# A change to a kernel

A Trainium2 kernel in Tile. Each change is traced through the code before it is run; then its result is given, and at the end why.

## The inputs

From the reference program:

~~~python
D_MODEL = 1024
BATCH = 1
SEQ = 128
DEPTH = 1
DEC_BATCH = 1
DEC_SEQ = 1024
PAST_LEN = 128
GRID_W = 64
GLA_HEADS = 4
GLA_DK = D_MODEL // 16
GLA_DV = D_MODEL // 8
GLA_LOWRANK = 16
GLA_GATE_NORM = 16.0
HGRN_HEADS = 4
HGRN_EXPAND = D_MODEL // 8
HGRN_DV = D_MODEL // 8
GLA_KW = GLA_HEADS * GLA_DK
GLA_VW = GLA_HEADS * GLA_DV
HGRN_KW = HGRN_HEADS * HGRN_EXPAND
HGRN_VW = HGRN_HEADS * HGRN_DV
IN_SIZES = (GLA_KW, GLA_KW, GLA_VW, GLA_VW, 2 * GLA_LOWRANK, HGRN_KW, 2 * HGRN_KW, HGRN_VW, HGRN_VW)
IN_WIDTH = GLA_KW * 2 + GLA_VW * 2 + 2 * GLA_LOWRANK + HGRN_KW * 3 + HGRN_VW * 2
FFN_HIDDEN = ((8 * D_MODEL // 3 + 127) // 128) * 128
CONV_W = 3
CHUNK = 16
EPS = 1e-6
kernel_name = 'hybrid_gla_hgrn2_diffusion_step'
_drawn_inputs = setup_inputs
def setup_inputs(seed: int = 0) -> dict:
    key = jax.random.key(seed)
    ks = jax.random.split(key, 24)
    n = lambda i, shape: jax.random.normal(ks[i], shape, jnp.float32)
    return {
        'x_prompt': n(0, (BATCH, SEQ, D_MODEL)),
        'x_sample': n(1, (DEC_BATCH, DEC_SEQ, D_MODEL)),
        'state_gla': 0.5 * n(2, (DEC_BATCH, DEPTH, 2, GLA_HEADS, GLA_DK, GLA_DV)),
        'state_hgrn': 0.5 * n(3, (DEC_BATCH, DEPTH, 2, HGRN_HEADS, HGRN_EXPAND, HGRN_DV)),
        'c': n(4, (DEC_BATCH, D_MODEL)),
        'c_ctx': n(5, (D_MODEL,)),
        'w_ada': 0.5 * D_MODEL ** -0.5 * n(6, (DEPTH, D_MODEL, 6 * D_MODEL)),
        'b_ada': 0.02 * n(7, (DEPTH, 6 * D_MODEL)),
        'norm1': 1.0 + 0.02 * n(8, (DEPTH, D_MODEL)),
        'norm2': 1.0 + 0.02 * n(9, (DEPTH, D_MODEL)),
        'w_in': D_MODEL ** -0.5 * n(10, (DEPTH, D_MODEL, IN_WIDTH)),
        'w_gla_up': GLA_LOWRANK ** -0.5 * n(11, (DEPTH, 2, GLA_LOWRANK, GLA_KW)),
        'b_gla': 0.1 * n(12, (DEPTH, 2, GLA_KW)),
        'hgrn_lb': 0.5 * n(13, (DEPTH + 1, 2, HGRN_KW)),
        'gla_norm': 1.0 + 0.02 * n(14, (DEPTH, GLA_DV)),
        'hgrn_norm': 1.0 + 0.02 * n(15, (DEPTH, HGRN_DV)),
        'w_out': D_MODEL ** -0.5 * n(16, (DEPTH, D_MODEL, D_MODEL)),
        'w_ffn_up': D_MODEL ** -0.5 * n(17, (DEPTH, D_MODEL, 2 * FFN_HIDDEN)),
        'ffn_conv': (CONV_W * CONV_W) ** -0.5 * n(18, (DEPTH, CONV_W, CONV_W, 2 * FFN_HIDDEN)),
        'b_ffn_conv': 0.02 * n(19, (DEPTH, 2 * FFN_HIDDEN)),
        'w_ffn_down': FFN_HIDDEN ** -0.5 * n(20, (DEPTH, FFN_HIDDEN, D_MODEL)),
        'final_norm': 1.0 + 0.02 * n(21, (D_MODEL,)),
    }
def setup_inputs(seed=0):
    import zlib
    import numpy as np
    out = dict(_drawn_inputs(seed))
    spreads = {}
    factors = {'state_gla': 8.0,
     'state_hgrn': 7.513,
     'norm2': 8.0,
     'gla_norm': 8.0,
     'hgrn_norm': 8.0,
     'b_ffn_conv': 8.0,
     'final_norm': 2.749}
    for name, (base, spread) in spreads.items():
        noise = np.random.default_rng([zlib.crc32(name.encode()), seed]).standard_normal(out[name].shape)
        drawn = base * np.exp(spread * noise) if base else spread * noise
        out[name] = __import__('jax').numpy.asarray(drawn.astype(out[name].dtype))
    for name, factor in factors.items():
        out[name] = (out[name] * factor).astype(out[name].dtype)
    return out
~~~

## The kernel

This version passes the check below. Parts that the changes do not touch are left out, as marked.

~~~python
from contextlib import ExitStack, nullcontext
from itertools import chain
import concourse.bass as bass
import concourse.tile as tile
from concourse import mybir
from concourse._compat import with_exitstack
F32 = mybir.dt.float32
F32R = mybir.dt.float32r
BF16 = mybir.dt.bfloat16
U8 = mybir.dt.uint8
AF = mybir.ActivationFunctionType
ALU = mybir.AluOpType
PSUM = bass.MemoryType.PSUM
DRAM = bass.MemoryType.DRAM
P = 128
# ... lines 16 to 19 left out
KT = 8
BL = 384
# ... lines 22 to 28 left out
NROW = 16
# ... lines 30 to 40 left out
def kernel_body(ctx: ExitStack, tc: tile.TileContext, ins, outs, stop=None):
    nc = tc.nc
    y_prompt, y_sample, new_gla, new_hgrn = outs
    def pool(stack, name, bufs, space=None, side=None):
        kw = {} if space is None else {"space": space}
        if side is not None:
# ... lines 47 to 49 left out
    anchor = {}
    def after(key):
        return tc.issue_after(anchor[key].ins) if key in anchor else nullcontext()
# ... lines 53 to 62 left out
    ident = const.tile([P, P], F32, name="ident")
    mhalf = const.tile([P, 1], F32, name="mhalf")
    nc.gpsimd.memset(mhalf, -0.5)
    one_c = const.tile([P, 1], F32, name="one_c")
    nc.gpsimd.memset(one_c, 1.0)
# ... lines 68 to 86 left out
    def load_w(srcs, shape, eng, high=nc.scalar):
# ... lines 88 to 96 left out
        if isinstance(srcs, (list, tuple)):
            n = shape[-1] // len(srcs)
            for i, src in enumerate(srcs):
# ... lines 100 to 110 left out
    def split_w_out(f):
        for i, t in enumerate(load_w(w_out[f * P : (f + 1) * P, :], [D], nc.gpsimd)):
            nc.gpsimd.dma_start(scr_wo[f][:, i, :], t.bitcast(F32))
    def reload_w_out(f):
# ... lines 115 to 118 left out
        for i, t in enumerate((hi, lo)):
# ... lines 120 to 183 left out
    lo_t, hi_t, lo_f, hi_f = slice(0, 512), slice(512, NS), slice(0, 512), slice(512, D)
    def row(c, fs):
        return w_down[c * P : (c + 1) * P, fs]
    PRODUCTS = {
        1: lambda j: (scr_g[2 * j][:, lo_t], row(2 * j, lo_f)),
        2: lambda j: (scr_g[2 * j + 1][:, lo_t], row(2 * j + 1, lo_f)),
        3: lambda j: (scr_s[j][:, 3], row(2 * j + 1, hi_f)),
# ... lines 191 to 247 left out
    ps_x = pool(es_ps1, "ps_x", 1, PSUM)
    ps_a = pool(es_ps1, "ps_a", 1, PSUM)
    ps_o = pool(es_ps1, "ps_o", 2, PSUM)
    ps_mm = pool(es_ps1, "ps_mm", 2, PSUM)
    es_h = ExitStack()
    hp = pool(es_h, "h1", 48, side="right")
    es1 = ExitStack()
    pjp = pool(es1, "pj", 13)
    es0 = ExitStack()
    rowp = pool(es0, "rows", 1)
    wap_ = pool(es0, "wa", 12)
    xp = pool(es0, "x", 3)
    tp = pool(es0, "t", 7)
    crow = rowp.tile([16, P], F32, name="crow")
    nc.sync.dma_start(crow[0:8, :], ins["c_ctx"].rearrange("(k p) -> k p", p=P))
    nc.sync.dma_start(crow[8:16, :], ins["c"].rearrange("o (k p) -> (o k) p", p=P))
    nc.sync.dma_start(ident, ins["ident"])
    modr = {}
    def load_bias(gi, g):
        nc.vector.memset(modr[g], 0.0)
        t = modr[g][:, :]
        pitch = list(t.ap[0])[0]
        for v in range(2):
            dst = bass.AP(t.tensor, t.offset + v * pitch, [[32 * pitch, 4], [1, 512]])
            nc.scalar.dma_start(dst, ins["b_ada"][0, gi * 2048 : (gi + 1) * 2048].rearrange("(j n) -> j n", j=4))
    csil = rowp.tile([16, P], F32, name="csil")
    nc.scalar.activation(csil, crow, AF.Sigmoid)
    nc.vector.tensor_tensor(csil, csil, crow, op=ALU.mult)
    cT = mixc.tile([P, KT, 32], F32, name="cT")
    nc.vector.memset(cT, 0.0)
    pt = ps_x.tile([P, 512], F32, name="x", tag="x")
    nc.tensor.transpose(pt[:, 0:16], csil, ident[0:16, 0:16])
    nc.vector.tensor_copy(cT[:, :, 0:2], pt[:, 0:16].rearrange("p (v k) -> p k v", v=2))
    def ada_mm(ps, piece, kt, js):
        for i, j in enumerate(js):
            mm(
                ps[32 * j : 32 * j + 32, :],
                cT[:, kt, :],
                piece[:, i * 512 : (i + 1) * 512],
                start=(kt == 0),
                stop=(kt == KT - 1),
                skip_group_check=True,
            )
    modc = {}
# ... lines 292 to 301 stand in the diff
            nc.vector.tensor_copy(dst[:, 4 * jj : 4 * jj + 4, :], pt[:, :, 32 * j : 32 * j + 2])
    vrow = rowp.tile([P, P], F32, name="vrow")
    nc.vector.memset(vrow, 0.0)
    r = 0
    col = {}
    for nm, ap, n in (
        ("norm1", ins["norm1"].rearrange("o (k p) -> (o k) p", p=P), 8),
        ("norm2", ins["norm2"].rearrange("o (k p) -> (o k) p", p=P), 8),
        ("b_gla", ins["b_gla"].rearrange("o d (k p) -> (o d k) p", p=P), 4),
        ("lb", ins["hgrn_lb"].rearrange("l d (k p) -> (l d k) p", p=P), 16),
        ("gla_norm", ins["gla_norm"], 1),
        ("hgrn_norm", ins["hgrn_norm"], 1),
        ("conv_b", ins["b_ffn_conv"].rearrange("o (k p) -> (o k) p", p=P), 44),
    ):
        nc.scalar.dma_start(vrow[r : r + n, :], ap)
        col[nm] = r
        r += n
    vcol = const.tile([P, P], F32, name="vcol")
    x_in = {}
    def load_x(t):
        x_in[t] = (xp if t > 5 else wap_).tile([P, D], F32, name="xt", tag="xt" if t > 5 else "wa")
        nc.sync.dma_start(x_in[t], x_src(t))
    def rstd_of(sq_pool, x, tag, junk=None):
        if junk is None:
            junk = sq_pool.tile([P, D], BF16, name="junk", tag="junk" + tag, bufs=1)
        st = sq_pool.tile([P, 2], F32, name="st", tag="st" + tag, bufs=4)
        nc.scalar.activation(junk, x, AF.Square, accum_out=st[:, 0:1])
        nc.vector.tensor_scalar(st[:, 0:1], st[:, 0:1], 1.0 / D, EPS, op0=ALU.mult, op1=ALU.add)
        anchor["pow"] = nc.gpsimd.tensor_tensor(st[:, 1:2], st[:, 0:1], mhalf[:, 0:1], op=ALU.pow)
        return st
    def norm_x(t):
        st = rstd_of(tp, x_in[t], "p")
        nc.vector.tensor_scalar(x_in[t], x_in[t], st[:, 1:2], None, op0=ALU.mult)
    modA = [rowp.tile([2 * 32, 512], F32, name=f"modA{i}") for i in range(2)]
    for i in range(2):
        nc.vector.memset(modA[i], 0.0)
        t = modA[i][:, :]
        pitch = list(t.ap[0])[0]
        for v in range(2):
            dst = bass.AP(t.tensor, t.offset + v * pitch, [[32 * pitch, 2], [1, 512]])
            nc.scalar.dma_start(
                dst, ins["b_ada"][0, 0:2048].rearrange("(j h n) -> h j n", j=2, h=2)[i]
            )
    psA = []
    for i in range(2):
        ps = (ps_a, ps_mm)[i].tile([2 * 32, 512], F32, name="ada", tag=("ada", "mm")[i])
# ... lines 348 to 375 left out
    pt = ps_x.tile([P, 512], F32, name="x", tag="x")
    nc.tensor.transpose(pt[:, 0:P], vrow, ident)
    nc.vector.tensor_copy(vcol, pt[:, 0:P])
    s1 = [mixc.tile([P, 4, 2], F32, name=f"s1_{i}") for i in range(2)]
    b1 = [mixc.tile([P, 4, 2], F32, name=f"b1_{i}") for i in range(2)]
    def ada_first(i):
        nc.vector.tensor_tensor(modA[i], psA[i], modA[i], op=ALU.add)
        pt = ps_x.tile([P, 4, P], F32, name="x", tag="x")
        for q in range(4):
            nc.tensor.transpose(pt[:, q, 0:64], modA[i][:, q * P : (q + 1) * P], ident[0:64, 0:64])
        nc.vector.tensor_copy(b1[i], pt[:, :, 0:2])
        for v in range(2):
            nc.vector.scalar_tensor_tensor(
                s1[i][:, :, v],
                pt[:, :, 32 + v],
                one_c[:, 0:1],
                vcol[:, col["norm1"] + 4 * i : col["norm1"] + 4 * i + 4],
# ... lines 393 to 397 left out
    l0 = vcol[:, col["lb"] : col["lb"] + 8]
    l1 = vcol[:, col["lb"] + 8 : col["lb"] + 16]
# ... lines 400 to 409 left out
    def modulate(g, xns, s, b, hi, lo, psum, tpool, lo_eng, each=None, t_act=(), kts=range(KT)):
        for kt in kts:
            pool_, tag = psum[kt % len(psum)]
            pt = pool_.tile([P, BL], F32, name="x", tag=tag)
            for i in range(3):
                nc.tensor.transpose(pt[:, i * P : (i + 1) * P], xns[i][:, kt * P : (kt + 1) * P], ident)
            t = tpool.tile([P, BL], F32, name="tt", tag="tt")
            parts = [(0, BL, 1)] if g < 2 else [(0, 2 * P, 1), (2 * P, BL, 0)]
            for c0, c1, v in parts:
                if kt in t_act:
                    nc.scalar.activation(
                        t[:, c0:c1], pt[:, c0:c1], AF.Identity, scale=s(kt, v), bias=b(kt, v)
                    )
                    continue
                nc.vector.tensor_scalar(
                    t[:, c0:c1], pt[:, c0:c1], s(kt, v), b(kt, v), op0=ALU.mult, op1=ALU.add
# ... lines 426 to 430 left out
            if each is not None:
# ... lines 432 to 450 left out
    for g in (2, 1, 0):
# ... lines 452 to 457 left out
        def lr_part(kt, t):
# ... lines 459 to 462 left out
            while parts_lr:
                kt, t = parts_lr.pop()
                j = kt % 4
                with tc.issue_after(last.ins) if last is not None else nullcontext():
# ... lines 467 to 511 left out
    s2 = const.tile([P, KT, 2], F32, name="s2")
    b2 = const.tile([P, KT, 2], F32, name="b2")
# ... lines 514 to 524 left out
    BN = [slice(b * BL, (b + 1) * BL) for b in range(3)]
    ORDER = (2, 1, 0)
    T_ORDER = (6, 7, 8, 3, 4, 5, 0, 1, 2)
    def proj_d_steps(w, b, done):
# ... lines 529 to 531 left out
        for kt in range(KT):
            for a, h in ((hi, h1h), (hi, h1l), (lo, h1h)):
                anchor["fill"] = mm(ps, a[:, kt, :], h[kt][b], start=(n == 0), stop=(n == 23))
# ... lines 535 to 538 left out
    def proj_t_steps(w, t, done):
        ps = ps_mm.tile([P, 2 * P], F32, name="mm", tag="mm")
        ts_ = slice(t % 3 * P, (t % 3 + 1) * P)
        n = 0
        for kt in range(KT):
            hi, lo = w[kt // 4]
            for h, a in ((h1h, hi), (h1h, lo), (h1l, hi)):
                anchor["fill"] = mm(
# ... lines 547 to 567 left out
    def g_steps(into, norm_col):
        w = next_w()
        for b in range(3):
            def done(ps, b=b):
# ... lines 572 to 574 left out
                nc.vector.scalar_tensor_tensor(
                    g, ps, vcol[:, norm_col : norm_col + 1], g, op0=ALU.mult, op1=ALU.mult
# ... lines 577 to 582 left out
    groups = []
    for n in range(6):
# ... lines 585 to 592 left out
        groups.append(u)
    groups[0].q, groups[0].k = first_q, first_k
# ... lines 595 to 600 left out
    placed = []
# ... lines 602 to 605 left out
    }
    def behind(kind, n, at):
        if n < 5 or at not in BEHIND[kind]:
            return nullcontext()
        return tc.issue_after(placed[BEHIND[kind][at]].ins)
    def fill_steps():
        early = []
        for f in range(2):
            early.append(qp.tile([P, 2, BL], F32R, name="me", tag="Q"))
            nc.sync.dma_start(early[f].bitcast(F32), scr_merged[0][0][:, f])
        es_h.close()
        late = again["late"] = pool(ctx, "late", 1, side="right")
        mh7 = late.tile([P, 3, 2, BL], F32R, name="mh7", tag="mh7")
        conv_c.append(late.tile([P, 396], F32, name="convc"))
        gate1[1] = late.tile([P, D], F32, name="gate1_1", tag="gate")
        last_head.extend(mh7[:, b] for b in range(3))
        wop = again["wo"] = pool(es_wo, "wo", 1, side="right")
        mht = pool(es_t, "mht", 3, side="right")
        mhs = pool(es_t, "mhs", 1, side="right")
        evp = pool(es_t, "ev", 2, side="right")
        for g in "BC":
            modr[g] = rawp.tile([P, 512], F32, name="modr", tag="raw")
            nc.sync.dma_start(modr[g], scr_mod[g])
        def load_merged(b, p):
            if p < 3:
                t = mht.tile([P, 2, 2, BL], F32R, name="mh", tag="mh")
                nc.sync.dma_start(t.bitcast(F32), scr_merged[p][b])
            else:
                t = mhs.tile([P, 1, 2, BL], F32R, name="mh6", tag="mh6")
                nc.sync.dma_start(t.bitcast(F32), scr_merged[p][b][:, 0:1])
            for i in range(2 if p < 3 else 1):
                assert (2 * p + i, b) in merged_done
            return t
        assert pos["issued"] == pos["used"] + 2
        ws = dict(enumerate(pos["got"][pos["used"] : pos["used"] + 2]))
        pos["used"] += 2
        ms = [None, load_merged(0, 1), load_merged(0, 2)]
        wos = {f: wop.tile([P, 2, D], F32R, name="wo", tag=f"wo{f}") for f in (3, 5, 4, 6)}
        for f in (3, 5, 4):
            held = nc.sync.dma_start(wos[f].bitcast(F32), scr_wo[f])
        with tc.issue_after(held.ins):
            ws[2] = next_w()
# ... lines 648 to 660 stand in the diff
            nc.sync.dma_start(gate[:, j * 512 : (j + 1) * 512], scr_mod["B"][rr : rr + 1, :].to_broadcast([P, 512]))
        for b in range(2):
            if b == 1:
                ms = [load_merged(b, p) for p in range(4)]
            for i in range(3):
                t = 3 * b + i
                xs = flat(vp.tile([P, NTILE, P], F32, name="v", tag="v"))
                nc.sync.dma_start(xs[:, 0:D], x_src(t))
                ts_ = slice(i * P, (i + 1) * P)
                pss = {}
                order = {0: FIRST, 2: LAST}.get(t, IN_ORDER)
                first = {f for half, f in order if (half, f) == next(x for x in order if x[0] == half)}.pop()
                for half, f in order:
                    cs = slice(half * 512, (half + 1) * 512)
                    if f == first:
                        pss[half] = ps_mm.tile([P, 512], F32, name="mm", tag="mm")
                    ps = pss[half]
                    for n, (a, wi) in enumerate(((0, 0), (0, 1), (1, 0))):
# ... lines 679 to 687 stand in the diff
                        nc.vector.tensor_tensor(e, e, xs[:, cs], op=ALU.add)
                        nc.gpsimd.dma_start(scr_pre[t][:, cs], e)
                    yield 3 * 512
                if t == 0:
                    cv = ins["ffn_conv"].rearrange("o a b (k p) -> (o a b k) p", p=P)
                    cr = flat(vp.tile([P, NTILE, P], F32, name="v", tag="v"))
                    nc.sync.dma_start(
                        cr[0:99, 0:512].rearrange("r (i p) -> r i p", i=4), cv.rearrange("(i r) p -> r i p", i=4)
                    )
                if t == 2:
                    pt = ps_a.tile([P, 512], F32, name="ada", tag="ada").rearrange("p (j n) -> p j n", j=4)
                    for j in range(4):
                        nc.tensor.transpose(pt[:, j, 0:99], cr[0:99, j * P : (j + 1) * P], ident[0:99, 0:99])
                    nc.vector.tensor_copy(conv_c[0].rearrange("p (j n) -> p j n", j=4), pt[:, :, 0:99])
                if t == 4:
                    pos["end"] = n_in + 4
                    w_late.update({f: ws[f] for f in range(1, 7)})
                    w_late[7] = next_w()
    FILL_COLS = 12 * 21 * 512
    REST_COLS = FILL_COLS // 3
    parts = [(v_steps, (groups[0].v,), V_COLS)]
    pairs = {}
    def part_cols(into, nm, scale=1.0):
        parts.append((cols_steps, (into, nm, scale), D_COLS))
    def part_v(into):
        parts.append((v_steps, (into,), V_COLS))
    def part_g(n):
        u = groups[n]
        for i in range(len(u.heads)):
            parts.append((g_steps, (u.g[i], col["gla_norm" if u.gla else "hgrn_norm"]), D_COLS))
    part_cols(groups[1].q, "qj", 0.125)
    part_cols(groups[1].k, "kj")
    part_v(groups[1].v)
    for n in range(2, 6):
        part_g(n - 2)
        m = groups[n]
        for into, nm in ((m.f, "fj"), (m.bb, "bj"), (m.q, "qj")):
            part_cols(into, nm)
        if n % 2 == 0:
            m.vpair = groups[n + 1].vpair = []
            part_v(m.vpair)
# ... lines 729 to 750 left out
    def gates(u, b):
        fb = fbp.tile([P, 2, BL], F32, name="fb", tag="fb")
        k = kp.tile([P, 2, BL], F32, name="k", tag="k")
        if u.gla:
# ... lines 755 to 757 left out
            for d in range(2):
                ps = ps_o.tile([P, BL], F32, name="o", tag="o")
                mm(ps, u.wup[:, d, :], lrs, start=True, stop=True)
                bc = vcol[:, col["b_gla"] + 2 * d + u.tau : col["b_gla"] + 2 * d + u.tau + 1]
# ... lines 762 to 764 left out
            with tc.issue_after(first.ins), after("sigmoid"):
                ld = nc.scalar.preload_act_table_set("natural_log_exp_and_others")
            with tc.issue_after(ld.ins):
                for d in range(2):
# ... lines 769 to 771 left out
                    nc.scalar.activation(a, a, AF.Ln, bias=one_c[:, 0:1])
# ... lines 773 to 790 left out
    def levels(u, b, fb, k, k0):
# ... lines 792 to 795 left out
        S = [sp.tile([P, 3, P], F32, name="S", tag="S") for _ in u.heads]
# ... lines 797 to 818 left out
        def queries(lev, src, i, j, r0, r1):
            c = i * P + j * LB
            if lev < NLOW:
                h = 1 << max(lev, 0)
                if src is not Q:
                    return src[r0:r1, c : c + LB]
                return aps(Qf_, c, [[2 * h, LB // (2 * h)], [BL + h, 2], [1, h]], r0, r1)
# ... lines 826 to 828 left out
            return (src[r0:r1, o] if src is Q else src[r0:r1])[:, c : c + w]
        def burst(*parts):
# ... lines 831 to 837 left out
            with tc.high_priority(offset=BURST_AHEAD):
                for (lev, keys, src), got in zip(parts[::-1], strips[::-1]):
                    for i in range(3):
                        for j in range(P // LB):
                            js = slice(j * LB, (j + 1) * LB)
                            for ps, (r0, r1) in zip(got, u.heads):
                                with tc.issue_after(last.ins) if last is not None else nullcontext():
                                    last = mm(
                                        ps[js, i, :],
                                        keys[r0:r1, i * P + j * LB : i * P + (j + 1) * LB],
                                        queries(lev, src, i, j, r0, r1),
# ... lines 849 to 859 left out
                n = P // w
                nc.vector.copy_predicated(
                    S_.rearrange("p i (j n) -> p i j n", j=n),
                    masks[:, lev : lev + 1, :].rearrange("p o (j n) -> p o j n", j=n).to_broadcast([P, 3, n, w]),
                    ps.unsqueeze(2).to_broadcast([P, 3, n, w]),
                )
        k_0 = mixed(kf_, 0)
        (diag, s0), last = burst((-1, k0, q), (0, k_0, Q))
        for SL_, ps in zip(SL, diag):
            nc.scalar.activation(SL_, ps, AF.Copy, scale=2.0 if u.gla else 1.0)
        keep(0, s0)
        update(0)
        yield last
        for lev in (1, 3, 5):
            ka, qa = mixed(kf_, lev), mixed(Qf_, lev)
            update(lev)
            kb = mixed(kf_, lev + 1)
            yield last
            strips, last = burst((lev, ka, qa), (lev + 1, kb, Q))
            for n in range(2):
                keep(lev + n, strips[n])
            update(lev + 1)
            if lev == 3:
                for S_, SL_ in zip(S, SL):
                    for j in range(LB, P, LB):
                        nc.scalar.activation(S_[j : j + LB, :, j : j + LB], SL_[j : j + LB], AF.Copy)
            if lev == 5:
                tl = sm.tile([P, 2, 3], F32, name="tl", tag="tl")
                nc.vector.tensor_copy(tl, aps(ff_, P - 1, [[BL, 2], [P, 3]]))
                u.tot[b] = tl
            yield last
        yield last
    def state_steps(u, b, k):
        tl = u.tot[b]
        for i in (2, 1, 0):
            c = 3 * b + i
            need = [d for d in range(2) if not (d == 0 and c == 7) and not (d == 1 and c == 0)]
            yield "keys", 0
            pku = ps_x.tile([P, 4, P], F32, name="x", tag="x")
            pk, pu = pku[:, 0:2, :], pku[:, 2:4, :]
            for d in need:
                nc.tensor.transpose(pk[:, d, :], k[:, d, i * P : (i + 1) * P], ident)
# ... lines 902 to 908 stand in the diff
                for v, (r0, r1) in zip(u.v, u.heads):
                    anchor["mm"] = mm(pu[r0:r1, d, :], kts[:, d, r0:r1], v[:, c, :], start=True, stop=True, skip_group_check=True)
            if c == 8:
                for d in range(2):
                    o = stp.tile([P, P], F32, name="st", tag="st")
                    nc.scalar.activation(o, pu[:, d, :], AF.Copy)
                    nc.gpsimd.dma_start(u.new(d), o)
            else:
                if 0 in need:
                    u.stf[c + 1] = stp.tile([P, P], F32, name="st", tag="st")
                    nc.scalar.activation(u.stf[c + 1], pu[:, 0, :], AF.Copy)
                if 1 in need:
                    u.stb[c - 1] = stp.tile([P, P], F32, name="st", tag="st")
                    nc.vector.scalar_tensor_tensor(
                        u.stb[c - 1], u.stb[c], tl[:, 0, i : i + 1], pu[:, 1, :], op0=ALU.mult, op1=ALU.add
                    )
            if b == 0 and i == 0:
                for c in range(7):
                    nc.vector.scalar_tensor_tensor(
                        u.stf[c + 1],
                        u.stf[c],
                        u.tot[c // 3][:, 1, c % 3 : c % 3 + 1],
                        u.stf[c + 1],
                        op0=ALU.mult,
                        op1=ALU.add,
                    )
    def out_first(u, i, b):
        r0, r1 = u.heads[i]
        S, Q = u.res[b][0][i], u.res[b][1]
        po = ps_o.tile([P, 3, P], F32, name="o", tag="o")
        for j in range(3):
            c = 3 * b + j
            o = po[:, j, :]
            cs = slice(j * P, (j + 1) * P)
            anchor["mm"] = mm(o, S[:, j, :], u.v[i][:, c, :], start=True, stop=(c == 8))
            if c < 8:
                mm(o, Q[r0:r1, 1, cs], u.stf[c][r0:r1, :], start=False, stop=False)
                anchor["mm"] = mm(o, Q[r0:r1, 0, cs], u.stb[c][r0:r1, :], start=False, stop=True)
        return out_norm(u, po)
    def out_norm(u, po):
        on = (pjp if u is groups[5] else op_).tile([P, 3, P], F32, name="on", tag="pj" if u is groups[5] else "on")
        ss = sm.tile([P, 2, 3], F32, name="ss", tag="ss")
# ... lines 951 to 957 left out
    def out_inter(u, b):
        Q = u.res[b][1]
        pos_ = [ps_o.tile([P, 3, P], F32, name="o", tag="o") for _ in u.heads]
        for j in range(2 if b == 2 else 3):
            c = 3 * b + j
            for d, st in ((1, u.stf[c]), (0, u.stb[c])):
                for po, (r0, r1) in zip(pos_, u.heads):
                    anchor["mm"] = mm(
                        po[:, j, :],
                        Q[r0:r1, d, j * P : (j + 1) * P],
                        st[r0:r1, :],
# ... lines 969 to 981 left out
    def out_second(u, i, b, on):
        pt = ps_o.tile([P, BL], F32, name="o", tag="o")
        for j in range(3):
            anchor["turned"] = nc.tensor.transpose(pt[:, j * P : (j + 1) * P], on[:, j, :], ident)
        rs = flat(on)
        nc.vector.tensor_tensor(rs, pt, u.g[i][b], op=ALU.mult)
        if u is groups[5]:
            nc.scalar.activation(last_head[b][:, 0, :], rs, AF.Copy)
            split_lo(nc.vector, last_head[b][:, 1, :], rs, last_head[b][:, 0, :])
            return
        if u is groups[2] or u is groups[4]:
# ... lines 993 to 995 left out
        lo = rs.bitcast(F32R)
        nc.scalar.activation(hi, rs, AF.Copy)
        split_lo(nc.vector, lo, rs, hi)
        f = 2 * u.tau + i if u.gla else 4 + u.hd
        for j, part in enumerate((hi, lo)):
            nc.gpsimd.dma_start(scr_merged[f // 2][b][:, f % 2, j, :], part.bitcast(F32))
        merged_done.add((f, b))
    def out_steps(u):
        if u.gla:
            for b, (first, second) in enumerate(((7, 9), (10, 12), (15, 17)) if u.tau == 0 else ((9, 11), (12, 14), (15, 17))):
# ... lines 1006 to 1009 left out
                for i, on in enumerate(ons):
# ... lines 1011 to 1013 left out
        before = None
        for b in range(3):
            yield "full", 3 + b
            on = out_first(u, 0, b)
            if before is not None:
# ... lines 1019 to 1023 left out
    class Steps:
# ... lines 1025 to 1027 left out
        def step(self, kind, slot=99):
            if self.next is None or self.next[0] != kind or self.next[1] > slot:
# ... lines 1030 to 1032 left out
        def drain(self):
            while self.next is not None:
# ... lines 1035 to 1050 left out
    def ada_product():
# ... lines 1052 to 1054 left out
        if kt == 0 and half == 0:
            ada_ps[g] = ps_a.tile([P, 512], F32, name="ada", tag="ada")
# ... lines 1057 to 1065 left out
        if kt == KT - 1 and half == 1:
            modr[g] = rawp.tile([P, 512], F32, name="modr", tag="raw")
            load_bias("ABC".index(g), g)
            nc.vector.tensor_tensor(modr[g], ada_ps[g], modr[g], op=ALU.add)
            nc.gpsimd.dma_start(scr_mod[g], modr[g])
# ... lines 1071 to 1074 left out
    def stream(goal, after):
        nonlocal streamed
        while streamed < goal:
            with tc.issue_after(after.ins) if after is not None else nullcontext():
                got = next(steps, None)
            if got is None:
# ... lines 1081 to 1084 left out
    for n, u in enumerate(groups):
# ... lines 1086 to 1092 left out
        for bi, b in enumerate(ORDER):
            fb, k, k0 = ready
            lv = levels(u, b, fb, k, k0)
            for slot in range(8):
                at = 8 * bi + slot
                if n == 5 and at in BEHIND["burst"]:
                    anchor["paced"] = placed[BEHIND["burst"][at]]
                last = anchor["mm"] = next(lv)
                if (2, 0, 6) <= (n, bi, slot) < (5, 0, 0) and slot % 2 == 0:
                    with tc.issue_after(last.ins):
# ... lines 1103 to 1105 left out
                with tc.issue_after(last.ins):
# ... lines 1107 to 1109 left out
                if slot == 5 and (b > 0 or n < 5):
                    if b > 0:
                        ready = gates(u, b - 1)
                    else:
                        start_group(groups[n + 1])
                        ready = gates(groups[n + 1], 2)
                for part in range(2):
                    with tc.issue_after(last.ins):
                        if part == 0:
                            with behind("keys", n, at):
                                states.step("keys")
                            if n == 5:
                                while slots["held"]:
                                    slots["held"].pop(0)()
                        outs_.step("full", at)
                        if part == 1:
                            outs_.step("full", at)
                    goal = GOALS[n] + (GOALS[n + 1] - GOALS[n]) * (16 * bi + 2 * slot + part + 1) / 48
                    stream(goal, None if n == bi == 0 else anchor["mm"] if n == 5 else last)
                    if n < 5 and slot % 2 == 0 and part == 1:
                        anchor["paced"] = anchor["fill"]
            drain(lv)
            states.drain()
            states = Steps(state_steps(u, b, k))
        outs_.drain()
        outs_ = Steps(out_steps(u))
    tail = 0
    for it in (states, outs_):
        while it.next is not None:
            it.step(it.next[0])
            tail += 1
            stream(GOALS[6] + min(REST_COLS * tail / 13, REST_COLS - 2 * 3 * 512), anchor["mm"])
    with tc.issue_after(anchor["turned"].ins):
        drain(steps)
    while ada_todo or ada_open:
        ada_load()
        ada_product()
    ran = {}
    def run(eng, fn):
        if ran.get("free"):
            return fn()
        with tc.issue_after(ran[eng].ins) if eng in ran else nullcontext():
            ran[eng] = fn()
# ... lines 1153 to 1159 stand in the diff
                r[nm] = t[:, half]
                c0 = (row - 1) * HID
                nc.sync.dma_start(
                    r[nm].rearrange("p (k c) -> p k c", k=4),
                    w_up[half * 512 : (half + 1) * 512, c0 : c0 + P].rearrange("(k p) c -> p k c", p=P),
                )
        def split(nm, place, keep):
            hi = fbp.tile([P, 512], F32R, name="up_hi", tag="fb")
            lo = fbp.tile([P, 512], F32R, name="up_lo", tag="fb") if keep else r[place].bitcast(F32R)
            run("act", lambda: nc.scalar.activation(hi, r[place], AF.Copy))
            run("dve", lambda: split_lo(nc.vector, lo, r[place], hi))
            for i, t in enumerate((hi, lo)):
                nc.gpsimd.dma_start(scr_up[i][:, UP0.index(nm)], t.bitcast(F32))
        def in_place(to, a, b, op):
            run("dve", lambda: nc.vector.tensor_tensor(r[to], r[a], r[b], op=op))
        split("22", "22", True)
        split("21", "21", True)
        in_place("22", "21", "22", ALU.add)
        with after("kept"):
            split("11", "11", True)
        in_place("21", "11", "21", ALU.subtract)
        split("s3", "21", False)
        in_place("11", "22", "11", ALU.subtract)
        split("s1", "22", False)
        split("12", "12", True)
        in_place("12", "12", "11", ALU.subtract)
        split("s2", "11", False)
        split("s4", "12", False)
    prepare_up()
    es1.close()
    es_t.close()
    modr.clear()
    es_ps1.close()
    wpb = {"h": pool(es_w, "wh2", 1), "l": pool(es_w, "wl2", 1)}
    slots["w"] = [wpb]
    pos.update(end=n_out, slots=2)
    es_ps2 = ExitStack()
    ps_u = pool(es_ps2, "ps_u", 3, PSUM)
    ps_p = pool(es_ps2, "ps_p", 2, PSUM)
    es_e = ExitStack()
    acce = pool(es_e, "acce", 1, side="right")
# ... lines 1201 to 1216 left out
    modr["B"] = mbq.tile([P, 704], F32, name="modrB")[:, 0:512]
    nc.sync.dma_start(modr["B"], scr_mod["B"])
# ... lines 1219 to 1222 left out
    def gate_bc(t, js, v, halves=(0, 1)):
        for half in halves:
            j = js[half]
            pt = ps_p.tile([P, 512], F32, name="x", tag="x")
            rr = 32 * j + v
            run("pe", lambda: mm(pt, ident[:, rr : rr + 1].to_broadcast([P, P]), modr["B"], start=True, stop=True))
            run("act", lambda: nc.scalar.activation(t[:, half * 512 : (half + 1) * 512], pt, AF.Copy))
    def scaled(kt, v, dst, src, on_act=None):
        if kt % 2 if on_act is None else on_act:
            run("act", lambda: nc.scalar.activation(
                dst, src, AF.Identity, scale=s2[:, kt, v : v + 1], bias=b2[:, kt, v : v + 1]
            ))
        else:
            run("dve", lambda: nc.vector.tensor_scalar(
                dst, src, s2[:, kt, v : v + 1], b2[:, kt, v : v + 1], op0=ALU.mult, op1=ALU.add
            ))
    pieces = (slice(0, 256), slice(256, 512))
# ... lines 1240 to 1260 left out
    def load_mh(t):
        mh = mhs_[t] = mhq.tile([P, 7, 2, P], F32R, name="mh", tag=f"mh{t % 2}")
        cs = slice((t - 6) * P, (t - 5) * P)
# ... lines 1264 to 1287 left out
    def turn3(g, kt):
        pt = turned[g, kt] = ps_p.tile([P, BL], F32, name="x", tag="x")
        def fn():
            for i in range(3):
                last = nc.tensor.transpose(pt[:, i * P : (i + 1) * P], xns[3 * g + i][:, kt * P : (kt + 1) * P], ident)
            return last
        run("pe", fn)
    def modulate3(g, kt):
        k, kk, pt = kt // 4, kt % 4, turned[g, kt]
        if g == 0:
            scaled(kt, 1, RAW[k, 0][:, kk, 0:BL], pt)
        else:
            scaled(kt, 1, RAW[k, 0][:, kk, BL:512], pt[:, 0:P])
            scaled(kt, 1, RAW[k, 1][:, kk, 0:256], pt[:, P:BL])
    def turn2(k2):
        pt = turned[2, k2] = ps_p.tile([P, 2, 256], F32, name="x", tag="x")
        def fn():
            for h in range(2):
                kt = 2 * k2 + h
                for i in range(2):
                    last = nc.tensor.transpose(pt[:, h, i * P : (i + 1) * P], xns[6 + i][:, kt * P : (kt + 1) * P], ident)
# ... lines 1309 to 1312 left out
    def turn_prompt():
        for q in range(2):
            pt = turned["p", q] = ps_p.tile([P, 4, P], F32, name="x", tag="x")
            def fn():
                for j in range(4):
                    kt = 4 * q + j
                    last = nc.tensor.transpose(pt[:, j, :], xns[8][:, kt * P : (kt + 1) * P], ident)
                return last
            run("pe", fn)
    def modulate_prompt(kt):
        run("act", lambda: nc.scalar.activation(
            again["p"][:, kt, :], turned["p", kt // 4][:, kt % 4, :], AF.Identity, scale=s2[:, kt, 0:1], bias=b2[:, kt, 0:1]
        ))
    def head7(t):
        us[t] = ps_u.tile([P, D], F32, name="u", tag="u")
        ts_ = slice(t % 3 * P, (t % 3 + 1) * P)
        def fn():
            for n, (a, wi) in enumerate(((0, 0), (0, 1), (1, 0))):
                for cs in (slice(0, 512), slice(512, D)):
# ... lines 1332 to 1337 left out
    def heads(t, n0, n1):
        if n0 == 0:
            us[t] = ps_u.tile([P, D], F32, name="u", tag="u")
        def product(at):
            f = HEADS[t][at]
            for n, (a, wi) in enumerate(((0, 0), (0, 1), (1, 0))):
                lhs = last_head[2][:, a, (t - 6) * P : (t - 5) * P] if f == 7 else mhs_[t][:, f, a, :]
                for cs in (slice(0, 512), slice(512, D)):
# ... lines 1346 to 1349 left out
        for at in range(n0, n1):
# ... lines 1351 to 1497 left out
    def next_slots(now, before22):
        for x in range(4):
# ... lines 1500 to 1502 left out
            if (new["21"] < new["11"]) == (new["22"] < new["12"]):
                new.update(s1=now["11"], s4=now["s2"], s2=now["12"], s3=now["s3"])
# ... lines 1505 to 1507 left out
    def last_pairs(plan):
        u = plan[-1]
        free = (set(range(9)) - set(u.values())).pop()
        return [sorted(x) for x in ((u["s1"], free), (u["s4"], u["21"]), (u["11"], u["s2"]), (u["12"], u["s3"]))]
# ... lines 1512 to 1518 left out
    SLOT = plan_slots([dict(zip(("21", "22", "11", "12", "s1", "s4", "s2", "s3"), (6, 7, 4, 0, 3, 8, 2, 5)))])
    def sorted_by_slot(c, names):
        return sorted(names, key=lambda nm: SLOT[c][nm])
    def at(c, nm):
        if nm in ("11", "12", "21", "22"):
            row = nm[0]
            return ra[:, 2 * (row == "2") + sorted_by_slot(c, (row + "1", row + "2")).index(nm)]
        return sr[:, 0 if nm == "s1" else 3 if nm == "s3" else 1 + sorted_by_slot(c, ("s4", "s2")).index(nm)]
    def load_row(c, row):
        for half in range(2):
            c0 = c * P if row == 1 else HID + c * P
            nc.sync.dma_start(
                at(c, f"{row}{half + 1}"),
                w_up[half * 512 : (half + 1) * 512, c0 : c0 + P].rearrange("(k p) c -> p k c", p=P),
            )
    def split_parts(c, names):
# ... lines 1535 to 1537 left out
        first = {"11": 0, "12": 0, "21": 2, "22": 2, "s1": 0, "s4": 1, "s2": 1, "s3": 3}[names[0]]
# ... lines 1539 to 1548 left out
    def weight_sums(c, eng):
        r = {nm: at(c, nm) for nm in SLOT[c]}
        eng.tensor_tensor(r["s1"], r["21"], r["22"], op=ALU.add)
        eng.tensor_tensor(r["s2"], r["s1"], r["11"], op=ALU.subtract)
        eng.tensor_tensor(r["s4"], r["12"], r["s2"], op=ALU.subtract)
        return eng.tensor_tensor(r["s3"], r["11"], r["21"], op=ALU.subtract)
    def up_product(dst, c, a, b, start, stop, kts=range(4)):
        n = 3 * kts[0]
        for kt in kts:
            for x, y in (("h", "h"), ("h", "l"), ("l", "h")):
                last = mm(
                    dst,
# ... lines 1561 to 1569 left out
    W0 = {x: W0[:, i] for i, x in enumerate("hl")}
# ... lines 1571 to 1574 left out
    def load_first(nm, dst=None):
        for i, x in enumerate("hl"):
            to = dst[x] if dst else W[x][:, SLOT[0][nm]]
# ... lines 1578 to 1582 left out
    for nm in ("s1", "s2", "s4", "22", "21", "11", "s3", "12"):
# ... lines 1584 to 1613 left out
        return eng.tensor_tensor(at(1, to), at(1, a), at(1, b), op=op)
# ... lines 1615 to 1625 left out
    def first_sums():
        F, S = u[0]
# ... lines 1628 to 1638 left out
        with tc.issue_after(ran["dve"].ins):
# ... lines 1640 to 1665 left out
    sums = [t.rearrange("j p f -> p j f") for t in scr_t]
# ... lines 1667 to 1669 left out
    def sum_add(i, src):
        for q in range(0, P, 32):
            qs = slice(q, q + 32)
# ... lines 1673 to 1684 left out
    def conv_middle(u, ch, acc, ra=0, rb=NROW):
        bc = vcol[:, col["conv_b"] + ch : col["conv_b"] + ch + 1]
# ... lines 1687 to 1693 left out
    def conv_rest(u, ch, acc, ra=0, rb=NROW, part=slice(0, 8)):
# ... lines 1695 to 1698 left out
        for dy, dx in taps[part]:
            r0, r1 = max(ra, -dy), min(rb, NROW - dy)
            c0, c1 = max(0, -dx), min(GRID, GRID - dx)
            o = a3[:, r0:r1, c0:c1]
            last = nc.vector.scalar_tensor_tensor(
                o,
                u3[:, r0 + dy : r1 + dy, c0 + dx : c1 + dx],
# ... lines 1706 to 1711 left out
    def prompt_middle(pp, ch, acc):
        bc = vcol[:, col["conv_b"] + ch : col["conv_b"] + ch + 1]
# ... lines 1714 to 1735 left out
    def up(c, p, kts=range(4)):
# ... lines 1737 to 1740 left out
        chained(
            {
# ... lines 1743 to 1747 left out
                6: lambda: up_product(X, c, "s2", "t2", False, False),
# ... lines 1749 to 1757 left out
    def up_prompt(c, half):
        pk = pks[c]
        a, b = sorted(SLOT[c][f"{row}{half + 1}"] for row in (1, 2))
        def products():
            for kt in range(4):
                for n, (h, x) in enumerate((("h", "h"), ("h", "l"), ("l", "h"))):
# ... lines 1764 to 1774 left out
    def vec(fn):
        with tc.issue_after(anchor["vec"].ins) if "vec" in anchor else nullcontext():
            anchor["vec"] = fn()
    def gate_tap(c, i):
        vec(lambda: conv_rest(u[c][0], c, acc[c][0], part=slice(i, i + 1)))
    def up_tap(c, i):
        vec(lambda: conv_rest(u[c][1], 22 + c, acc[c][1], part=slice(i, i + 1)))
    def turn_prompt(c):
        pp = ps_p.tile([P, 2, P], F32, name="x", tag="x")
        def turned():
            for i in range(2):
                last = nc.tensor.transpose(pp[:, i, :], pt_t[:, i * P : (i + 1) * P], ident)
# ... lines 1787 to 1790 left out
    def add_to(dst, a, nm):
        return nc.vector.tensor_tensor(dst, a, copies[nm], op=ALU.add)
    def fixed_rest(c):
# ... lines 1794 to 1803 left out
        if c - 1 in FIXED:
            with tc.issue_after(last.ins):
                nc.scalar.dma_start(scr_g[c - 1], gs[c - 1])
        nc.scalar.activation(acc[c][0], acc[c][0], AF.Silu)
        for i, dx in enumerate((-1, 1)):
# ... lines 1809 to 1812 left out
    def last_rest(c):
# ... lines 1814 to 1823 left out
        with tc.issue_after(last.ins):
# ... lines 1825 to 1833 left out
    def prompt_columns(c):
        pp = ps_p.tile([P, 2, P], F32, name="x", tag="x")
        def turned():
            for i in range(2):
                last = nc.tensor.transpose(pp[:, i, :], pt_t[:, i * P : (i + 1) * P], ident)
# ... lines 1839 to 1847 left out
    def second_conv(c):
        args = u[c][1], 22 + c, acc[c][1]
        with tc.issue_after(anchor["conv"].ins):
# ... lines 1851 to 1853 left out
            return conv_rest(*args, part=slice(0, 7))
    def second_gate(c):
# ... lines 1856 to 1863 left out
        if sums_todo and c > 0:
            with tc.issue_after(last.ins):
# ... lines 1866 to 1873 left out
    for c in range(NHID + 1):
# ... lines 1875 to 1888 left out
        if c == 1:
            second_lo("12")
            run("pool", lambda: second_sum("s2", "s1", "11", ALU.subtract, nc.gpsimd))
            run("pool", lambda: second_sum("s4", "12", "s2", ALU.subtract, nc.gpsimd))
            run("pool", lambda: second_sum("s3", "11", "21", ALU.subtract, nc.gpsimd))
            second_hi("s2", "s4")
            second_lo("s2", "s4")
# ... lines 1896 to 1940 left out
        if c and n:
            with tc.issue_after(anchor["p1"].ins) if c == 1 else nullcontext():
                last = split_slots(n, ("s1",), nc.gpsimd)
                with tc.issue_after(last.ins) if c == 1 else nullcontext():
# ... lines 1945 to 1947 left out
        F, S = u[c]
# ... lines 1949 to 1961 left out
        else:
# ... lines 1963 to 1965 left out
            if c < 3:
                with tc.issue_after(last.ins):
                    last = conv_rest(u[c - 1][1], 21 + c, acc[c - 1][1], part=slice(7, 8))
                with tc.issue_after(last.ins):
# ... lines 1970 to 1986 left out
        if c > 0 and n:
            with after("mid") if c in FIXED else tc.issue_after(anchor["copy"].ins) if c == 1 else nullcontext():
                split_slots(n, ("s2", "s4"), nc.gpsimd)
        if c == 1:
            with tc.issue_after(anchor["copy"].ins):
# ... lines 1992 to 2027 left out
    pos.update(end=len(seq), slots=6)
# ... lines 2029 to 2036 left out
    def load_gates():
        for v in (1, 0):
            gate2[v] = gpp.tile([P, D], F32, name=f"gate2_{v}")
            for half in range(2):
                rr = 32 * (2 + half) + v
                with tc.issue_after(anchor["load"].ins):
                    nc.sync.dma_start(gate2[v][:, HF[half]], scr_mod["C"][rr : rr + 1, :].to_broadcast([P, 512]))
# ... lines 2044 to 2046 left out
    def split_prompt():
        for c0 in range(0, NHID, 8):
# ... lines 2049 to 2052 left out
            cs = slice(c0, c0 + n)
            nc.scalar.activation(g_ph[:, cs], raw, AF.Copy)
            split_lo(nc.vector, g_pl[:, cs], raw, g_ph[:, cs])
    def load_y(t):
        ys[t] = yp.tile([P, D], F32, name=f"y{t}", tag=f"y{4 if t == 8 else t}")
        with tc.issue_after(anchor["load"].ins):
# ... lines 2059 to 2067 left out
    def square(t, half, cs=None, to=None):
        fs = cs or HF[half]
        to = half if to is None else to
# ... lines 2071 to 2090 left out
    def load_norm():
        with tc.issue_after(anchor["load"].ins):
            nc.sync.dma_start(fn, ins["final_norm"].rearrange("(o d) -> o d", o=1).to_broadcast([P, D]))
    def product(banks, start, stop, done, tail=0, head=0, beside={}, last=None):
        for js in ([tuple(range(head))] if head else []) + [(j,) for j in range(head, NPAIR - tail)] + ([tuple(range(NPAIR - tail, NPAIR))] if tail else []):
# ... lines 2096 to 2098 left out
            for i in range(4):
                ts_ = slice(i * P, (i + 1) * P)
                cols = pieces if last and i == 3 and js[-1] == NPAIR - 1 else (slice(0, 512),)
                for cs in cols:
                    for j, w in zip(js, ws):
                        for n, (a, b) in enumerate(((0, 0), (0, 1), (1, 0))):
                            with tc.issue_after(anchor["down"].ins) if j < head else nullcontext():
# ... lines 2106 to 2139 left out
    product(yb, True, True, with_copy(0, 0, yb, p1, ALU.add), beside=beside)
# ... lines 2141 to 2143 left out
    for c in range(NHID):
# ... lines 2145 to 2147 left out
        for n, (a, w) in enumerate(((g_ph, hi), (g_ph, lo), (g_pl, hi))):
# ... lines 2149 to 2171 left out
    def last_piece(i, cs):
        fs = slice(512 + cs.start, 512 + cs.stop)
        added = add_gated(i, 1, yb[i][:, cs], cs=fs)
        square(i, 1, cs=fs, to=1 if cs.start == 0 else 4)
        if cs.start:
            with tc.issue_after(added.ins):
# ... lines 2178 to 2181 left out
_INS = [
    "x_prompt", "x_sample", "state_gla", "state_hgrn", "c", "c_ctx", "w_ada", "b_ada", "norm1", "norm2",
# ... lines 2184 to 2192 left out
def _constants():
# ... lines 2194 to 2199 left out
    return {"ident": np.eye(P, dtype=np.float32), "masks": m}
# ... lines 2201 to 2206 left out
def build(nc, shapes, outs_kind="ExternalOutput", stop=None):
    ins = {
        n: nc.dram_tensor(f"in_{n}_dram", s, dt, kind="ExternalInput").ap() for n, (s, dt) in shapes.items()
    }
    outs = [
        nc.dram_tensor(f"out_{i}_dram", s, F32, kind="ExternalOutput").ap() for i, (s, _) in enumerate(_OUTS)
# ... lines 2213 to 2226 left out
~~~

## The check

Each version is built for the chip and then run in the instruction-level simulator with its race detector on. The run must end, and the outputs must be finite and agree with the reference within bounds. A version can fail by a data race, a semaphore race, a deadlock, NaN or inf, wrong values, a read of memory that it has not written, or a refusal by the build. The simulator fills memory that was never written with NaN and refuses most reads of bytes that still belong to an earlier tile. Tile gives a tile its slot at its first write; tiles of one tag take their slots in the order in which the code first writes them, while other ready work may be reordered; a deadlock over slots is found when the kernel is built. The race detector takes semaphore waits and drains, with what follows from them, as order. Queue order serves between TensorE's matmuls and transposes, except in the row-tile case below; on another engine it does not order a compute instruction's write after an earlier compute instruction's read, whatever the distance. It also counts as data races, when nothing orders them, two engines on one PSUM bank and 32-partition quadrant, reads included; two matmuls from different row tiles of one tiling mode into one bank and quadrant; and two Pool instructions in which different Q7 cores both read or both write the same 16 partitions, the cores being counted from each operand's start partition. A wait on an engine's compute instruction covers its earlier compute instructions. Most reads of SBUF or PSUM bytes last written under another tensor's name are refused, padding included.

## Change 1, to the kernel above

~~~diff
--- before.py
+++ after.py
@@ -292,10 +292,7 @@
     def ada_finish(g, ps):
         nc.vector.tensor_tensor(modr[g], ps, modr[g], op=ALU.add)
     def ada_cols(g, js, dst):
-        if g == "A":
-            pt = ps_x.tile([P, 4, P], F32, name="x", tag="x")
-        else:
-            pt = ps_a.tile([P, 512], F32, name="ada", tag="ada").rearrange("p (q n) -> p q n", q=4)
+        pt = ps_x.tile([P, 4, P], F32, name="x", tag="x")
         for q in range(4):
             nc.tensor.transpose(pt[:, q, :], modr[g][:, q * P : (q + 1) * P], ident)
         for jj, j in enumerate(js):
@@ -648,13 +645,18 @@
         nc.sync.dma_start(wos[6].bitcast(F32), scr_wo[6])
         ms.append(load_merged(0, 3))
         ws.update({f: (t[:, 0, :], t[:, 1, :]) for f, t in wos.items()})
-        ada_cols("B", (2, 3), b2)
-        def scales():
-            ada_cols("C", (0, 1), s2)
-            for v in range(2):
-                nc.vector.scalar_tensor_tensor(
-                    s2[:, :, v], s2[:, :, v], one_c[:, 0:1], vcol[:, col["norm2"] : col["norm2"] + 8], op0=ALU.add, op1=ALU.mult
-                )
+        pt = ps_a.tile([P, 512], F32, name="ada", tag="ada").rearrange("p (g q n) -> p g q n", g=2, q=4)
+        for i, (g, r0) in enumerate((("B", 64), ("C", 0))):
+            rs = slice(r0, r0 + 64)
+            for q in range(4):
+                nc.tensor.transpose(pt[:, i, q, :], modr[g][rs, q * P : (q + 1) * P], ident[rs, rs])
+        for i, dst in enumerate((b2, s2)):
+            for j in range(2):
+                nc.vector.tensor_copy(dst[:, 4 * j : 4 * j + 4, :], pt[:, i, :, 32 * j : 32 * j + 2])
+        for v in range(2):
+            nc.vector.scalar_tensor_tensor(
+                s2[:, :, v], s2[:, :, v], one_c[:, 0:1], vcol[:, col["norm2"] : col["norm2"] + 8], op0=ALU.add, op1=ALU.mult
+            )
         gate = gate1[1]
         for j in range(2):
             rr = 32 * j + 1
@@ -679,9 +681,6 @@
                         lhs = early[f][:, a, ts_] if b == 0 and f < 2 else ms[f // 2][:, f % 2, a, ts_]
                         anchor["fill"] = mm(ps, lhs, ws[f][wi][:, cs], start=(f == first and n == 0), stop=(f == 6 and n == 2))
                     placed.append(anchor["fill"])
-                    if len(placed) == 4:
-                        with tc.issue_after(anchor["fill"].ins):
-                            scales()
                     if f == 6:
                         e = evp.tile([P, 512], F32, name="ev", tag="ev")
                         nc.vector.tensor_tensor(e, ps, gate[:, cs], op=ALU.mult)
@@ -902,7 +901,7 @@
             kts = ktp.tile([P, 2, P], F32, name="kt", tag="kt")
             d0, d1 = need[0], need[-1] + 1
             kept = nc.scalar.activation(kts[:, d0:d1, :], pk[:, d0:d1, :], AF.Copy)
-            if u is groups[5] and c >= 6:
+            if u is groups[5] and c == 3:
                 anchor["kept"] = kept
             yield "product", 0
             for d in need:
@@ -1153,7 +1152,7 @@
     UP0 = ("11", "12", "21", "22", "s1", "s2", "s4", "s3")
     def prepare_up():
         r = {}
-        for row in (2, 1):
+        for row in (1, 2):
             t = rawp.tile([P, 2, 512], F32, name="up0", tag="raw")
             for half in range(2):
                 nm = f"{row}{half + 1}"
~~~

### Trace

1. The diff, hunk by hunk.
- Hunk 1, `ada_cols`: the `g == "A"` branch goes; `pt` always comes from `ps_x`, tag `x`, shape `[P, 4, P]`.
- Hunk 2, `fill_steps`: `ada_cols("B", ...)` and `scales()` give way to one `ps_a` tile, tag `ada`, viewed `[P, 2, 4, 64]`. Eight transposes read `modr["B"][64:128]`, `modr["C"][0:64]` and `ident[rs, rs]`. Four copies fill `b2` and `s2`, and the scaling of `s2` follows.
- Hunk 3: the call of `scales()` at `len(placed) == 4` goes, with its `issue_after`.
- Hunk 4, `state_steps`: `anchor["kept"]` is set at `c == 3` instead of `c >= 6`.
- Hunk 5, `prepare_up`: the two `up0` tiles (pool `rawp`, tag `raw`) are loaded in row order (1, 2) instead of (2, 1).

2. Hunk 1. Does any caller now land in the wrong pool? The two printed callers, for "B" and "C", are both removed by hunk 2. A caller for "A" got the same `ps_x` tile before. Any other caller would stand in lines that are left out. No printed behaviour changes.

3. Hunk 2, shapes. The tile is 512 fp32 per partition, 2048 bytes, exactly one bank. The view has n = 512 / (2 · 4) = 64. The input `modr[g][rs, q*P:(q+1)*P]` is `[64, 128]`, its transpose is `[128, 64]`, and `pt[:, i, q, :]` is `[128, 64]`. Both operands are fp32 in SBUF and start at the same partition `r0`. The output is in PSUM from partition 0. Column ranges:
- i = 0 (B): q = 0 writes 0:64, q = 3 writes 192:256.
- i = 1 (C): q = 0 writes 256:320, q = 3 writes 448:512.
All 512 columns on all 128 partitions are written before the copies read them.

4. Hunk 2, values. The old B call had js = (2, 3) and copied columns 64:66 and 96:98 of the full transpose, that is rows 64, 65, 96, 97 of `modr["B"]`. The new copy reads `pt[:, 0, :, 0:2]` and `pt[:, 0, :, 32:34]`; with r0 = 64 these are rows 64, 65 and 96, 97. The old C call had js = (0, 1), rows 0, 1, 32, 33; the new copy reads the same rows with r0 = 0. The destinations `dst[:, 0:4, :]` and `dst[:, 4:8, :]` are the same. `ident[64:128, 64:128]` is a 64×64 identity, since `ident` is `np.eye(P)`. The `scalar_tensor_tensor` loop is copied unchanged. The arithmetic matches the old version.

5. Hunk 2, first reads. `modr[g]` is written whole by `nc.sync.dma_start(modr[g], scr_mod[g])` at the head of `fill_steps`, under the same name, for both "B" and "C". The old code read all 128 rows of each; the new code reads half. That DMA closes the question.

6. Hunk 2, neighbours on TensorE. Which row tile does each transpose use? The Trainium skill, "TensorE: Matmul & The Clock Gate", states that the row of the tile position is taken from the partition where the operands start in SBUF, and that a transpose is a matmul in transpose mode.
- The four B transposes: 64 rows starting at partition 64, so row tile 64.
- The four C transposes: 64 rows starting at partition 0, so row tile 0.
Both sets have 64 contraction rows and the same operand shapes, so they share one tiling mode. The old transposes read `modr[g][:, ...]` with the full `ident`, 128 rows from partition 0, with no row tiling, and B and C each had a tile of their own.

7. Do the two sets meet in one bank and quadrant? Every output is `pt[:, i, q, :]`, partitions 0 to 127, so all four quadrants, and step 3 put all of `pt` in one bank. The Trainium skill, "PSUM — Partial Sum Buffer", states that different row tiles must not access one bank at the same time, that software has to synchronise them, and that two such writes into one bank and quadrant were measured to raise a collision error. Disjoint columns do not help, because the rule is per bank and quadrant.

8. Does anything order them? The last B transpose writes columns 192:256 and the next instruction in the loop, the first C transpose, writes 256:320.
- There is no data dependency: the columns are disjoint and neither set reads the other's output.
- All four `tensor_copy` instructions come after both sets in the code. Each waits on TensorE, and no transpose waits on a copy.
- Tile serialises same-bank pairs of two different engines. It gives two TensorE instructions queue order only, and the check does not accept queue order across row tiles.
- The C transposes wait on the DMA into `modr["C"]`, which is not downstream of any B transpose. The slot wait for tag `ada` belongs to the first write of the tile and concerns the earlier tile in that bank.
In the old code `ps_a` (bufs 1) handed the bank to the C tile only after the release of the B tile, that is after the VectorE copies. That wait is gone, and nothing replaces it. The pair is unordered on every schedule: a data race of the row-tile kind.

9. Hunk 3 and the `ada` slot. Before, the order of `ada` tiles was B, C (at the fourth entry of `placed`), then the conv tile at `t == 2`. Now it is the joint tile, then the conv tile. The joint tile is released after four copies that need only its transposes, so no cycle forms here. `placed.append` stays, so the indices of `BEHIND` hold. `modr["C"]` is released earlier, which frees a `raw` slot sooner.

10. Hunk 4. With `ORDER = (2, 1, 0)` and `i` in (2, 1, 0), c runs 8, 7, 6, then 5, 4, 3, then 2, 1, 0. The old anchor ended at c = 6; the new one is set once, at b = 1, i = 0. `states.step("keys")` traces it before `prepare_up()`. `with after("kept")` puts the ScalarE copy of `split("11", ...)` behind it, later than before. That split holds `fb` slots through `hi` and `lo`. The size of `fbp` is left out, so a slot cycle can be neither shown nor excluded.

11. Hunk 5. `r["11"]`, `r["12"]` now sit in the first `raw` tile and `r["21"]`, `r["22"]` in the second; names and source columns `c0 = (row - 1) * HID` are unchanged. Both tiles must be live together in either order, since `in_place("21", "11", "21", ...)` reads both. The first consumer, `split("22", ...)`, now waits for the second slot. Its `hi` and `lo` take `fb` slots only at their first write, after that load. The size of `rawp` is left out; the printed lines show no cycle.

12. Weighing. Shapes, values and first reads close in steps 3 to 5. A slot deadlock from hunks 4 and 5 would be met first, at the build, but it is only possible and no printed line shows it. A refusal of a transpose starting at partition 64 has no support either, as 64 is a legal tile position. The conflict of step 8 is certain on every schedule. The forecast is that the kernel builds and the race detector reports the B and C transposes, from row tiles 64 and 0, writing one `ps_a` bank with nothing ordering them.

Verdict before the run: it fails with a data race (chance of passing: 7 in 100).

### Result

The version failed with a data race.

~~~text
PsumBankConflict: PSUM bank conflict (core 0): PE WRITE(ada_8820) and the earlier PE WRITE(ada_8820) both use PSUM bank 3, partitions 0-31, and nothing orders them: the earlier instruction is PE instruction #5327 and engine PE is only synchronized with PE instructions through #5314. PSUM collision: two Tensor Engine matmuls from different row tiles (stationary operands at SBUF partitions 64 and 0, tiling mode 64x128) write the same PSUM bank quadrant (partitions 0-127 and 0-127) without ordering. The PE array runs different row tiles of one tiling mode concurrently; on trn2 this is NRT error 1004 (PSUM_COLLISION) at 4 or more fp32 columns per matmul and silently wrong sums at 1-2 columns.
Prior Instruction I-8824 :  PE Matmult out=[dt.float32@ada_8820_set+192:[[512, 128], [1, 64]]] in=[dt.float32@ident_74_set+8256:[[128, 64], [1, 64]], dt.float32@modr_8798_set+33152:[[512, 64], [1, 128]]] start_tensor_calc=True stop_tensor_calc=True is_transpose=True tile_size=(64, 128) tile_position=(64, 0)  update:S[PE_49]+=8
Current Instruction I-8825 :  PE Matmult wait:S[DMAHW0_49]>=304 out=[dt.float32@ada_8820_set+256:[[512, 128], [1, 64]]] in=[dt.float32@ident_74_set:[[128, 64], [1, 64]], dt.float32@modr_8800_set:[[512, 64], [1, 128]]] start_tensor_calc=True stop_tensor_calc=True is_transpose=True tile_size=(64, 128) tile_position=(0, 0) 
~~~

## Trying a fix

Step 8 found this fault. I-8824 is the last B transpose, tile_position (64, 0), ada_8820 from column 192; I-8825 is the first C transpose, (0, 0), column 256. PE #5327 precedes the latter, whose printed wait is only DMAHW0_49; PE is synchronised through #5314.

~~~diff
--- before.py
+++ after.py
@@ -647,9 +647,8 @@
         ws.update({f: (t[:, 0, :], t[:, 1, :]) for f, t in wos.items()})
         pt = ps_a.tile([P, 512], F32, name="ada", tag="ada").rearrange("p (g q n) -> p g q n", g=2, q=4)
-        for i, (g, r0) in enumerate((("B", 64), ("C", 0))):
+        for i, (g, r0, dst) in enumerate((("B", 64, b2), ("C", 0, s2))):
             rs = slice(r0, r0 + 64)
             for q in range(4):
                 nc.tensor.transpose(pt[:, i, q, :], modr[g][rs, q * P : (q + 1) * P], ident[rs, rs])
-        for i, dst in enumerate((b2, s2)):
             for j in range(2):
                 nc.vector.tensor_copy(dst[:, 4 * j : 4 * j + 4, :], pt[:, i, :, 32 * j : 32 * j + 2])
~~~

The B copies now stand before the C transposes. Tile serialises VectorE and TensorE on one bank of a tile, so C waits for copies that waited for all B transposes. Columns, destinations and the single bank stay the same. No slot is added, and the failing version built without a slot deadlock. The main risk is a fault in the late preparation, from the moved anchor or the row order, hidden behind the first report. Chance of passing: 87 in 100.

The patched version passed the check.

The pass confirms that the B copies between the two sets order them: the C transposes wait for VectorE, which waited for the B transposes. It is a cure, not run on a chip. Tile, bank and half-height transposes stay. Given up is the freedom of the C transposes to follow the B transposes without a wait: they now wait for the B copies. C transposes and B copies could not overlap before the patch either, since both use one bank and Tile serialises TensorE and VectorE there. The `c == 3` anchor, the row order and the single `ps_x` branch passed together, none tested alone. No other printed place needs mending.

## Why change 1 failed

The deciding rule stands in the Trainium skill, "PSUM — Partial Sum Buffer": different row tiles must not write one bank at once, and software has to order them. Before the change two facts protected these lines: both sets ran with all 128 rows from partition 0, and `ps_a` (bufs 1) gave C its tile only after the copies out of B. A chip would be harmed too (not run): at 64 fp32 columns, the skill page's measurement is error 1004 from 4 columns up.

The trace in hindsight. Steps 6 to 8 decided it, and they hold: row tiles 64 and 0, one bank, and no wait between the sets.

Steps 2, 10 and 11 rested on left-out lines: other callers of `ada_cols` and the sizes of `fbp` and `rawp`. The failing version built and reached the race detector, so there was no slot deadlock and the transpose from partition 64 was not refused. The patched version leaves `ada_cols` without its branch, the `c == 3` anchor and the row order (1, 2) as the change made them, so together they are harmless under the check; whether `ada_cols` has other callers is still not shown. The values of step 4 were compared only in the patched version, where they agree with the reference within bounds.

To carry over. When a change slices the operands of matmuls or transposes to fewer partitions with different start partitions and packs their outputs into one PSUM tile, check whether two row tiles write the same bank and quadrant with no wait that orders them. Disjoint columns and TensorE queue order do not separate them.
